# A change to a kernel

A Trainium2 kernel in Tile. Each change is traced through the code before it is run; then its result is given, and at the end why.

## The inputs

From the reference program:

~~~python
D_MODEL = 1024
BATCH = 1
SEQ = 128
DEPTH = 1
DEC_BATCH = 1
DEC_SEQ = 1024
PAST_LEN = 128
GRID_W = 64
MIX_WIDTH = D_MODEL
LRU_WIDTH = MIX_WIDTH // 2
LRU_BLOCKS = 8
LRU_BLOCK_W = LRU_WIDTH // LRU_BLOCKS
LRU_CONV_WIDTH = 4
LRU_CONV_PAD_LEFT = 2
LRU_C = 8.0
RET_WIDTH = MIX_WIDTH - LRU_WIDTH
RET_HEADS = 4
RET_HEAD_DIM = RET_WIDTH // RET_HEADS
RET_CHUNK = 128
IN_WIDTH = 2 * LRU_WIDTH + 4 * RET_WIDTH
FFN_HIDDEN = ((8 * D_MODEL // 3 + 127) // 128) * 128
FFN_CONV_WIDTH = 3
N_MOD = 6
EPS = 1e-6
kernel_name = 'hymba_rglru_retention_convffn_dit_step'
~~~

The reference program's inputs, by name, type and shape:

~~~text
x_prompt: float32 [1, 128, 1024]
x_sample: float32 [1, 1024, 1024]
state_lru_fw: float32 [1, 1, 512]
state_lru_bw: float32 [1, 1, 512]
state_ret_fw: float32 [1, 1, 4, 128, 128]
state_ret_bw: float32 [1, 1, 4, 128, 128]
c: float32 [1, 1024]
c_ctx: float32 [1024]
norm1_w: float32 [1, 1024]
w_mod: float32 [1, 1024, 6144]
b_mod: float32 [1, 6144]
w_in: float32 [1, 1024, 3072]
lru_conv_w: float32 [1, 4, 512]
lru_conv_b: float32 [1, 512]
lru_wa_fw: float32 [1, 8, 64, 64]
lru_ba_fw: float32 [1, 512]
lru_wx_fw: float32 [1, 8, 64, 64]
lru_bx_fw: float32 [1, 512]
lru_lambda_fw: float32 [1, 512]
lru_wa_bw: float32 [1, 8, 64, 64]
lru_ba_bw: float32 [1, 512]
lru_wx_bw: float32 [1, 8, 64, 64]
lru_bx_bw: float32 [1, 512]
lru_lambda_bw: float32 [1, 512]
ret_decay_fw: float32 [1, 4]
ret_decay_bw: float32 [1, 4]
ret_gn_w: float32 [1, 512]
w_out: float32 [1, 1024, 1024]
norm2_w: float32 [1, 1024]
ffn_w_gate: float32 [1, 1024, 2816]
ffn_w_up: float32 [1, 1024, 2816]
ffn_conv_w: float32 [1, 3, 3, 2816]
ffn_conv_b: float32 [1, 2816]
ffn_w_down: float32 [1, 2816, 1024]
final_norm_w: float32 [1024]
~~~

## The kernel

This version passes the check below. Parts that the changes do not touch are left out, as marked.

~~~python
import numpy as np
import concourse.bass as bass
import concourse.tile as tile
from concourse import mybir
F32 = mybir.dt.float32
F32R = mybir.dt.float32r
BF16 = mybir.dt.bfloat16
AF = mybir.ActivationFunctionType
ALU = mybir.AluOpType
MUL, ADD, SUB = ALU.mult, ALU.add, ALU.subtract
D = 1024
T = 1152
NB = 3
BW = 384
NT = 9
KD = 8
LW = 512
FH = 2816
NF = 22
EPS = 1e-6
U = T
# ... lines 22 to 33 stand in the diff
        self.v, self.i = views, -1
    def __call__(self):
        self.i += 1
        return self.v[self.i % len(self.v)]
def body(tc, I, O):
    nc = tc.nc
    V, S, G, PE, Q = nc.vector, nc.scalar, nc.gpsimd, nc.tensor, nc.sync
    from contextlib import ExitStack
    ctx = ExitStack()
    with ctx:
# ... lines 44 to 47 left out
        dp = ctx.enter_context(tc.tile_pool(name="dp", bufs=1, space=bass.MemoryType.DRAM))
        ps = pp.tile([128, 8, 512], F32, name="ps")
        ysc = dp.tile([NT, KD, 128, 128], F32, name="ysc")
        x2sc = dp.tile([NT, 128, D], F32, name="x2sc")
        rvec = dp.tile([2, 4, 128], F32, name="rvec")
        tvec = dp.tile([4, 256], F32, name="tvec")
        mrow = dp.tile([2, 2, D], F32, name="mrow")
        def new(n):
            uid[0] += 1
            return cp_.tile([128, n], F32, name="c%d" % uid[0])
        uid = [0]
        ident, par = new(128), new(NP)
        silu_c, Ac1, Bc1, Ac2, Bc2 = (new(16) for _ in range(5))
# ... lines 61 to 67 stand in the diff
            return wp.tile([128, 1024], F32R, name="wh", tag="wh", bufs=3)
        def wl():
            return wp.tile([128, 1024], F32R, name="wl", tag="wl", bufs=3)
        def wg():
            return wp.tile([128, 1024], F32, name="wg", tag="g", bufs=2)
        def wt():
            return wp.tile([128, 1024], F32, name="wt", tag="wt", bufs=2)
        def ht_(n=U, dt=F32R, name="h"):
            return hp.tile([128, n], dt, name=name, tag="h")
        pj = tc.tile_pool(name="pj", bufs=1)
        pq = pj.__enter__()
        def u_(name, n=U, dt=F32):
            return pq.tile([128, n], dt, name=name, tag="u", bufs=NU)
        def t_(name, n, bufs):
# ... lines 82 to 89 stand in the diff
            return ps[:, b0:b0 + NB, 0:BW]
        gb = Rot([0, 3])
        sbk = Rot([6, 7])
        def mm(out, l, r, start, stop):
            PE.matmul(out, l, r, start=start, stop=stop, skip_group_check=True)
        after = None
        def prep(src, n=1024, new=None):
            with tc.high_priority(offset=PREP):
                raw, h, l = (a()[:, :n] for a in new or (wr, wh, wl))
                with tc.issue_after(after) if after else ExitStack():
                    Q.dma_start(raw, src)
# ... lines 101 to 113 stand in the diff
            S.dma_start(row, I["crow"][:, c * D:(c + 1) * D])
            S.activation(row, row, AF.Silu)
            G.partition_broadcast(dst, row)
# ... lines 117 to 141 stand in the diff
        def x_norm(t):
            ss, rs = stat[:, t:t + 1], stat[:, 16 + t:17 + t]
            if t < DSQ:
                S.activation(mj(), xt[t], AF.Square, accum_out=ss)
            else:
                V.scalar_tensor_tensor(mj(), xt[t], 1.0, xt[t], MUL, MUL, accum_out=ss)
            V.tensor_scalar(ss, ss, 1.0 / D, EPS, MUL, ADD)
            G.tensor_tensor(rs, ss, mh[:, 0:1], ALU.pow)
            if t < XS:
                V.tensor_scalar(xt[t], xt[t], rs, None, MUL)
            else:
# ... lines 153 to 161 stand in the diff
            na, y, s, s2, p = (sm[:, 16 * i:16 * i + 16] for i in range(1, 6))
            V.tensor_scalar(na, lamdec, -1.0, None, MUL)
            V.tensor_tensor(na, na, lamdec, ALU.min)
            G.tensor_tensor(y, ecol[:, 0:16], na, ALU.pow)
            V.tensor_scalar(s, y, 2.0, None, ADD)
# ... lines 167 to 170 left out
            for n in (13, 11, 9, 7, 5, 3):
                V.scalar_tensor_tensor(p, p, 1.0 / n, s2, ADD, MUL)
            V.scalar_tensor_tensor(p, p, 1.0, s, ADD, MUL)
            V.tensor_scalar(na, lamdec, -1.0, 0.0, MUL, ALU.max)
            V.scalar_tensor_tensor(p, p, 2.0, na, MUL, ADD)
            V.tensor_scalar(negsp, p[:, 0:8], -8.0, None, MUL)
            V.tensor_scalar(halfsp, p[:, 0:8], 4.0, None, MUL)
            return p
# ... lines 179 to 277 stand in the diff
        V.tensor_copy(vec[:, 8:12], rcol[:, 0:4])
        V.tensor_copy(vec[:, 12:16], rcol[:, 16:20])
        b = sbk()
        PE.transpose(ps[0:16, b, 0:128], vec, ident)
        vrow = t_("so", 128, 1)
        V.tensor_copy(vrow[0:16, :], ps[0:16, b, 0:128])
        for i in range(2):
            Q.dma_start(tvec[:, i * 128:(i + 1) * 128], vrow[4 * i:4 * i + 4, :])
            Q.dma_start(rvec[i], vrow[8 + 4 * i:12 + 4 * i, :])
        def mtile(i, kind, c):
            if i in early:
                return early[i]
# ... lines 290 to 300 stand in the diff
                v = gcol[:, 8 * c:8 * c + 8]
                V.tensor_tensor(v, v, pc(P_BG + 8 * g, 8), ADD)
            b = sbk()
            PE.transpose(ps[0:16, b, 0:128], gcol, ident)
            S.activation(grow[0:16, 0:128], ps[0:16, b, 0:128], AF.Copy)
            Q.dma_start(mrow[g].rearrange("c (k n) -> (c k) n", n=128), grow[0:16, 0:128])
        todo = [(m, k) for m in (1, 2, 3) for k in range(KD)]
        def mod_step():
            if not todo:
                return
            m, k = todo.pop(0)
            with tc.high_priority(offset=PREP):
                mod_bg(m, k, (Bc2, Ac2, gcol)[m - 1], crow, mj(), wg(), True)
            if m == 1:
# ... lines 315 to 322 stand in the diff
            cw = [pc(P_CW + 4 * j + c) for j in range(4)]
            for j in (0, 1, 3):
                for lo, hi in ((0, 128), (128, T)):
                    s, e = (lo + 2 - j, hi) if j < 2 else (lo, hi - 1)
                    V.scalar_tensor_tensor(xc[:, s:e], lx[:, s + j - 2:e + j - 2], cw[j], xc[:, s:e], MUL, ADD)
            xh, xl = u_("xh", dt=F32R), u_("xl", dt=F32R)
            S.activation(xh, xc, AF.Copy)
            V.tensor_tensor(xl, xc, xh.bitcast(F32), SUB)
            yield
            gw = [a.rearrange("p (g m) -> p g m", m=128) for a in wgt]
            def gate(i, dst):
                g = gb()
                gemm_T(g, (gw[0][:, i, :], gw[1][:, i, :]), [xh], [xl])
                S.activation(b3(dst), psg(g), AF.Sigmoid, bias=pc(P_GB + 4 * i + c))
            bufs = []
            for d in range(2):
                bufs.append((u_("P"), u_("Q")))
# ... lines 340 to 342 left out
            for d in range(2):
                P, Qq = bufs[d]
                Tt = u_("T")
                ns, hs = negsp[:, 4 * d + c:4 * d + c + 1], halfsp[:, 4 * d + c:4 * d + c + 1]
                h0 = pc(P_H0 + 4 * d + c)
                S.activation(Tt, P, AF.Tanh, scale=hs)
                S.activation(P, P, AF.Exp, scale=ns)
                V.tensor_tensor(Qq, Qq, xc, MUL)
                V.scalar_tensor_tensor(Tt, P, 1.0, Tt, ADD, MUL)
                V.scalar_tensor_tensor(P, Tt, 2.0, Tt, SUB, MUL)
                S.activation(P, P, AF.Sqrt, scale=-1.0)
                V.tensor_scalar(Tt, Tt, -1.0, 1.0, MUL, ADD)
                V.tensor_tensor(Qq, Qq, P, MUL)
                if d == 0:
                    V.tensor_tensor_scan(P[:, 0:128], Tt[:, 0:128], Qq[:, 0:128], 0.0, MUL, ADD)
                    V.tensor_tensor_scan(P[:, 128:], Tt[:, 128:], Qq[:, 128:], h0, MUL, ADD)
                    V.tensor_copy(nlru[:, c:c + 1], P[:, 0:1])
                else:
                    V.tensor_tensor_scan(P[:, 0:128][:, ::-1], Tt[:, 0:128][:, ::-1], Qq[:, 0:128][:, ::-1],
                                         0.0, MUL, ADD)
                    V.tensor_tensor_scan(P[:, 128:][:, ::-1], Tt[:, 128:][:, ::-1], Qq[:, 128:][:, ::-1],
                                         h0, MUL, ADD)
                    V.tensor_copy(nlru[:, 4 + c:5 + c], P[:, 127:128])
            Pf, Pb = bufs[0][0], bufs[1][0]
            V.tensor_tensor(Pf, Pf, Pb, ADD)
            yield
            gl, = mtile(4 + c, "l", c)
            V.tensor_tensor(Pf, Pf, gl, MUL)
            Q.dma_start(ysc[:, 2 * c].rearrange("t p i -> p t i"), Pf.rearrange("p (t i) -> p t i", i=128))
            yield
        def ret(h):
            RK, = mtile(12 + h, "k", h)
# ... lines 375 to 381 stand in the diff
            for i in range(2):
                Q.dma_start(msk[:, 128 * (i + 1):128 * (i + 2)], rvec[i, h:h + 1].to_broadcast([128, 128]))
            mT, hf, hb = (msk[:, i * 128:(i + 1) * 128] for i in range(3))
# ... lines 385 to 418 stand in the diff
            RG, = mtile(20 + h, "g", h)
            yield
            for blk in range(3):
                b = sbk()
                for i in range(3):
                    t = 3 * blk + i
                    mm(ps[:, b, i * 128:(i + 1) * 128], tl(RK, t), tl(RQ, t), True, True)
                am, qf, qb = t_("am", BW, 1), t_("qf", BW, 1), t_("qb", BW, 1)
                r3 = lambda v: v.rearrange("p (c n) -> p c n", n=128)
                V.tensor_tensor(r3(am), r3(ps[:, b, 0:BW]), bc(mT[:, ::-1]), MUL)
                qs = RQ[:, blk * BW:(blk + 1) * BW]
# ... lines 430 to 436 stand in the diff
                    o = ps[:, bo, i * 128:(i + 1) * 128]
# ... lines 438 to 458 stand in the diff
                for i in range(3):
                    st = bnst[:, 6 * i:6 * i + 6]
                    V.bn_stats(st, ps[:, bo, i * 128:(i + 1) * 128])
                    V.bn_aggr(bnag[:, 2 * i:2 * i + 2], st)
                var, rstd = gsc[:, 0:3], gsc[:, 3:6]
                V.tensor_scalar(var, ag[:, :, 1], EPS, None, ADD)
                G.tensor_tensor(rstd, var, mh[:, 0:3], ALU.pow)
                for i in range(3):
                    V.tensor_scalar(tl(on, i), ps[:, bo, i * 128:(i + 1) * 128], bnag[:, 2 * i:2 * i + 1],
                                    rstd[:, i:i + 1], SUB, MUL)
                b = sbk()
                for i in range(3):
                    PE.transpose(ps[:, b, i * 128:(i + 1) * 128], tl(on, i), ident)
                sl = slice(blk * BW, (blk + 1) * BW)
                V.scalar_tensor_tensor(RG[:, sl], ps[:, b, 0:BW], pc(P_GN + h), RG[:, sl], MUL, MUL)
# ... lines 474 to 490 stand in the diff
        h2 = [fp.tile([128, KD, U], F32R, name="h2%d" % i) for i in range(2)]
        h2h, h2l = ([v[:, k, :] for k in range(KD)] for v in h2)
        woh = [ht_(D, name="woh") for _ in range(KD)]
        wol = [ht_(D, name="wol") for _ in range(KD)]
        Y = {}
        def y_load(t, part):
            if part == 0:
                Y[t] = (wh(), wl())
            y, (h, l) = wr(), Y[t]
            sl = slice(0, 768) if part == 0 else slice(768, 1024)
            ks = slice(0, 6) if part == 0 else slice(6, 8)
            Q.dma_start(y[:, sl].rearrange("p (k i) -> p k i", i=128), ysc[t, ks].rearrange("k p i -> p k i"))
            S.activation(h[:, sl], y[:, sl], AF.Copy)
            V.tensor_tensor(l[:, sl], y[:, sl], h[:, sl].bitcast(F32), SUB)
        def wo_prep(k):
            raw = wr()
            Q.dma_start(raw, I["wout"][k])
            S.activation(woh[k], raw, AF.Copy)
            G.tensor_tensor(wol[k], raw, woh[k].bitcast(F32), SUB)
        def nat(pair, xh, xl, w_h, w_l, first, last, hs=(0, 1)):
            for h in hs:
                for i, (a, w) in enumerate(((xh, w_h), (xh, w_l), (xl, w_h))):
                    mm(ps[:, pair + h, :], a, w[:, h * 512:(h + 1) * 512], first and i == 0, last and i == 2)
        def y_mm(t, k, pair):
            h, l = Y[t]
            sl = slice(k * 128, (k + 1) * 128)
            nat(pair, h[:, sl], l[:, sl], woh[k], wol[k], k == 0, k == KD - 1)
        def post(t, pair):
            xv = wr()
            Q.dma_start(xv, I["x"][t * 128:(t + 1) * 128])
            tm = wt()
            c = 0 if t == 0 else 1
            V.tensor_tensor(tm.rearrange("p (h n) -> p h n", h=2), ps[:, pair:pair + 2, :],
                            g1[c].rearrange("p (h n) -> p h n", h=2), MUL)
            V.tensor_tensor(xv, xv, tm, ADD)
            Q.dma_start(x2sc[t], xv)
            ss, rs = stat[:, t:t + 1], stat[:, 16 + t:17 + t]
            S.activation(tm, xv, AF.Square, accum_out=ss)
# ... lines 529 to 531 left out
            ht = fp.tile([128, KD, 128], F32, name="ht", tag="ht")
            for q in range(2):
# ... lines 534 to 537 left out
                for i in range(4):
                    k = 4 * q + i
                    S.activation(ht[:, k], ps[:, b, i * 128:(i + 1) * 128], AF.Identity,
                                 bias=Bc2[:, 8 * c + k:8 * c + k + 1], scale=Ac2[:, 8 * c + k:8 * c + k + 1])
# ... lines 542 to 571 left out
        acc = [ht_(D, F32, "acc") for t in range(NT)]
        A = [(ht_(name="ah"), ht_(name="al")) for _ in range(2)]
        gr, cvs = ht_(dt=F32, name="gr"), [ht_(dt=F32, name="cva") for _ in range(2)]
        rs3 = lambda v: v[:, 128:].rearrange("p (r c) -> p r c", c=64)
        def ffn_gate(n):
            cva = cvs[n % 2]
            w = prep(I["wffn"][n, 0])
            g = 0
            gemm_T(g, w, h2h, h2l)
            S.activation(b3(cva), psg(g), AF.Identity, bias=pc(P_FB + n), scale=pc(P_FW + 9 * n + 4))
            S.activation(b3(gr), psg(g), AF.Copy)
            gs, cs = rs3(gr), rs3(cva)
            for j in range(9):
                dr, dc = j // 3 - 1, j % 3 - 1
                if dr == 0 and dc == 0:
                    continue
                wt = pc(P_FW + 9 * n + j)
                rl, rh, cl, ch = max(0, -dr), 16 - max(0, dr), max(0, -dc), 64 - max(0, dc)
                o = cs[:, rl:rh, cl:ch]
                V.scalar_tensor_tensor(o, gs[:, rl + dr:rh + dr, cl + dc:ch + dc], wt, o, MUL, ADD)
                if dr == 0:
                    o = cva[:, max(0, -dc):128 - max(0, dc)]
                    V.scalar_tensor_tensor(o, gr[:, max(0, dc):128 - max(0, -dc)], wt, o, MUL, ADD)
            S.activation(cva, cva, AF.Gelu_apprx_tanh)
        def ffn_up(n):
            cva = cvs[n % 2]
            w = prep(I["wffn"][n, 1])
            g = 3
            gemm_T(g, w, h2h, h2l)
            with tc.high_priority(offset=150):
                V.tensor_tensor(b3(cva), b3(cva), psg(g), MUL)
            ah, al = A[n % 2] if n < NF - 1 else (h2h[0], h2l[0])
            S.activation(ah, cva, AF.Copy)
            V.tensor_tensor(al, cva, ah.bitcast(F32), SUB)
            return ah, al
        pf = Rot([6, 3, 0, 6, 3, 6, 0, 6, 0])
        AA = {}
        def down_mm(t, pair, n, w, first, last, hs=(0, 1)):
            ah, al = AA[n]
            sl = slice(t * 128, (t + 1) * 128)
            nat(pair, ah[:, sl], al[:, sl], w[0], w[1], first, last, hs)
        def hv(v):
            return v.rearrange("p (h n) -> p h n", h=2)
        def ffn_down(n):
            w = prep(I["wdown"][n])
            for t in range(NT):
                pair = pf()
                down_mm(t, pair, n, w, True, True)
                if n == 0:
                    V.tensor_copy(hv(acc[t]), ps[:, pair:pair + 2, :])
                else:
# ... lines 623 to 679 stand in the diff
    col = lambda a, n: np.asarray(a).reshape(n, 128).T
    d = {}
    d["x"] = np.concatenate([f["x_prompt"][0], f["x_sample"][0]], 0)
    par = np.zeros((128, NP), np.float32)
    def put(o, a):
        par[:, o:o + a.shape[1]] = a
    put(P_N1, col(f["norm1_w"][0], 8))
    put(P_N2, col(f["norm2_w"][0], 8))
    put(P_CW, col(f["lru_conv_w"][0], 16))
    put(P_CB, col(f["lru_conv_b"][0], 4))
    for i, n in enumerate(("lru_ba_fw", "lru_bx_fw", "lru_ba_bw", "lru_bx_bw")):
        put(P_GB + 4 * i, col(f[n][0], 4))
    for i, s in enumerate(("fw", "bw")):
# ... lines 693 to 696 left out
    bm = f["b_mod"][0].reshape(6, D)
    for i, m in enumerate((1, 0, 3, 4)):
        put(P_BM + 8 * i, col(bm[m], 8))
    put(P_FW, f["ffn_conv_w"][0].reshape(9, NF, 128).transpose(2, 1, 0).reshape(128, 9 * NF))
    put(P_FB, col(f["ffn_conv_b"][0], NF))
# ... lines 702 to 705 left out
    for i, m in enumerate((2, 5)):
        put(P_BG + 8 * i, col(bm[m], 8))
    put(P_C, np.stack([col(f["c_ctx"], 8), col(f["c"][0], 8)], 2).reshape(128, 16))
    d["par"] = par
    d["ident"] = np.eye(128, dtype=np.float32)
    wm = f["w_mod"][0].reshape(D, 6, 8, 128).transpose(1, 2, 3, 0)
    d["wm"] = wm[[1, 3, 4, 2, 5]]
    d["wms"] = f["w_mod"][0].reshape(8, 128, 6, 8, 128)[:, :, 0].transpose(2, 1, 0, 3).reshape(8, 128, 1024)
    d["wms"] = np.stack([wm[0][k] if k in DVE_SHIFT else d["wms"][k] for k in range(8)])
    d["crow"] = np.concatenate([f["c_ctx"], f["c"][0]]).reshape(1, 2 * D)
    d["win"] = f["w_in"][0].reshape(8, 128, 24, 128).transpose(2, 1, 0, 3).reshape(24, 128, 1024)
    d["wfirst"] = d["win"][list(FIRST)].reshape(4, 128, 4, 2, 128).transpose(2, 1, 3, 0, 4).reshape(4, 128, 1024)
    wg = np.zeros((4, 128, 4, 128), np.float32)
# ... lines 719 to 731 left out
def kernel(**inputs):
# ... lines 733 to 736 left out
    I = {n: nc.dram_tensor("in_" + n, a.shape, mybir.dt.from_np(a.dtype), kind="ExternalInput").ap()
         for n, a in arrays.items()}
    O = {n: nc.dram_tensor("out_" + n, s, F32, kind="ExternalOutput").ap() for n, s in _OUTS.items()}
# ... lines 740 to 746 left out
~~~

## The check

Each version is built for the chip and then run in the instruction-level simulator with its race detector on. The run must end, and the outputs must be finite and agree with the reference within bounds. A version can fail by a data race, a semaphore race, a deadlock, NaN or inf, wrong values, a read of memory that it has not written, or a refusal by the build. The simulator fills memory that was never written with NaN and refuses most reads of bytes that still belong to an earlier tile. Tile gives a tile its slot at its first write; tiles of one tag take their slots in the order in which the code first writes them, while other ready work may be reordered; a deadlock over slots is found when the kernel is built. The race detector takes semaphore waits and drains, with what follows from them, as order. Queue order serves between TensorE's matmuls and transposes, except in the row-tile case below; on another engine it does not order a compute instruction's write after an earlier compute instruction's read, whatever the distance. It also counts as data races, when nothing orders them, two engines on one PSUM bank and 32-partition quadrant, reads included; two matmuls from different row tiles of one tiling mode into one bank and quadrant; and two Pool instructions in which different Q7 cores both read or both write the same 16 partitions, the cores being counted from each operand's start partition. A wait on an engine's compute instruction covers its earlier compute instructions. Most reads of SBUF or PSUM bytes last written under another tensor's name are refused, padding included.

## Change 1, to the kernel above

~~~diff
--- before.py
+++ after.py
@@ -22,12 +22,17 @@
 P_N1, P_N2, P_CW, P_CB, P_GB, P_LAM, P_H0, P_GN = 0, 8, 16, 32, 36, 52, 385, 68
 P_BM, P_FW, P_FB, P_NE, P_DL, P_C, P_BG = 72, 104, 302, 324, 352, 353, 369
 NP = 393
-AFTER = 'm7'
-SEQ = 'w0 m1 m2 w1 m3 m4 w2 m5 w3 m6 x3 x4 m7 x5'
-RC, XS, BA = (0, 1), 9, True
+AFTER = 'x2'
+SEQ = 'm0 x4 x5 w0 m1 m2 w1 m3 x6 m4 w2 m5 m6 w3 m7 e x7 x8 x0 x1 x2'
+RC, XS, BO = (1, 6), 9, (1, 2, 0)
 WARM, NU, DSQ, M0 = 12, 14, 9, 6
-DVE_SHIFT = (1, 4, 6)
-ORDER = ['LRLRRLRLRR', 'LRLLRRRRRL', 'LRRLLRRRLR', 'LRRRRRRLLL']
+XN, HLP, C0, CD, ET = ((0, 6), (1, 3)), (2, 1, 1), 8, 1, 5
+PA, PB = (), (0,2,4,6)
+SHL = {(0, 4): (0,), (0, 5): (1,), (0, 6): (2,), (0, 7): (3,), (1, 0): (4,), (1, 1): (5,), (1, 2): (6,), (1, 3): (7,)}
+TORD = (1, 2, 3, 0, 4, 5, 6, 7, 8)
+DVE_SHIFT = (0, 1, 2, 3, 4, 5, 6, 7)
+ORDER = ("L0 R0 L0 R0 R0 L0 R0 R0 L0 R0 L1 R1 R1 L1 R1 R1 L1 R1 R1 L1 "
+         "R2 R2 L2 R2 R2 L2 R2 R2 L2 R3 R3 R3 R3 L3 R3 R3 L3 L2 L3 L3")
 FIRST = (0, 12, 16, 8)
 class Rot:
     def __init__(self, views):
@@ -61,7 +66,7 @@
         rcol, ecol = new(28), new(28)
         negsp, halfsp = new(8), new(8)
         stat, mh = new(32), new(8)
-        nlru, b1c, gcol = new(8), new(16), new(16)
+        nlru, b1c, gcol, mc = new(8), new(16), new(16), new(56)
         def wr():
             return wp.tile([128, 1024], F32, name="wr", tag="wr", bufs=4)
         def wh():
@@ -82,8 +87,8 @@
             return pq.tile([128, n], F32, name=name, tag=name, bufs=bufs)
         def pc(o, n=1):
             return par[:, o:o + n]
-        hh = [ht_(name="hh") for _ in range(KD)]
-        hl = [ht_(name="hl") for _ in range(KD)]
+        hh = [ht_(U + 2, name="hh") for _ in range(KD)]
+        hl = [ht_(U + 2, name="hl") for _ in range(KD)]
         def b3(v):
             return v.rearrange("p (b n) -> p b n", b=NB)
         def psg(b0):
@@ -101,13 +106,16 @@
                 S.activation(h, raw, AF.Copy)
                 G.tensor_tensor(l, raw, h.bitcast(F32), SUB)
             return h, l
-        def gemm_T(b0, w, xh, xl, blks=(0, 1, 2), ks=None):
+        def cols(b, shift):
+            return slice(b * BW, (b + 1) * BW) if not shift else slice(0 if b == 0 else 2 + b * BW, 2 + (b + 1) * BW)
+        def gemm_T(b0, w, xh, xl, shift=False):
             h, l = (a.rearrange("p (k m) -> p k m", m=128) for a in w)
             nk = len(xh)
-            for k in ks or range(nk):
+            for k in range(nk):
                 for i, (a, x) in enumerate(((h, xh), (h, xl), (l, xh))):
-                    for j, b in enumerate(blks):
-                        mm(ps[:, b0 + j, :BW], a[:, k, :], x[k][:, b * BW:(b + 1) * BW],
+                    for b in range(NB):
+                        o = slice(2 if shift and b else 0, BW + 2 if shift else BW)
+                        mm(ps[:, b0 + b, o], a[:, k, :], x[k][:, cols(b, shift)],
                            k == 0 and i == 0, k == nk - 1 and i == 2)
         def silu_row(c, dst, new):
             row = new()[0:1, :]
@@ -117,25 +125,24 @@
             return dst
         xt, msc, msh = {}, {}, {}
         def x_load(t):
-            xt[t] = wg() if t < 2 else wr() if t == 2 else u_("xt", D)
+            n = len(xt)
+            xt[t] = u_("xt", D) if 3 <= n < 6 or n == 8 else wg() if n % 6 < 2 else wr()
             return Q.dma_start(xt[t], I["x"][t * 128:(t + 1) * 128])
         def mod_load(k):
-            msc[k], msh[k] = u_("msc", D), u_("msh", D)
-            Q.dma_start(msc[k], I["wm"][0, k])
-            return Q.dma_start(msh[k], I["wms"][k])
+            msc[k] = u_("msc", D)
+            return Q.dma_start(msc[k], I["wm"][0, k])
+        def shift_load(k):
+            msh[k] = wr()
+            return S.dma_start(msh[k], I["wms"][k])
         crow = [wt() for c in range(2)]
         zero = t_("msk", BW, 1)
         V.memset(zero, 0.0)
         for _ in range(WARM):
             mm(ps[:, 0, :BW], zero[:, 0:128], zero, True, True)
         S.dma_start(par, I["par"])
-        for c in range(2):
-            silu_row(c, crow[c], lambda: u_("row", D))
+        silu_row(1, crow[1], lambda: u_("row", D))
         S.dma_start(ident, I["ident"])
-        x_load(0)
-        mod_load(0)
-        x_load(1)
-        x_load(2)
+        x_load(3 * BO[0])
         V.memset(ecol, float(np.e))
         V.memset(mh, -0.5)
         S.activation(silu_c, pc(P_C, 16), AF.Silu)
@@ -153,9 +160,6 @@
                 S.activation(xt[t], xt[t], AF.Copy, scale=rs)
         def mj():
             return pq.tile([128, D], BF16, name="mj")
-        with tc.high_priority(offset=300):
-            for t in range(3):
-                x_norm(t)
         def decays():
             sm = t_("am", BW, 1)
             lamdec = pc(P_LAM, 16)
@@ -179,99 +183,132 @@
         p = decays()
         def cond(v, k):
             return v.rearrange("p (c k) -> p c k", c=2)[:, :, k]
-        def mod_dot(dst, k, raw, rows, junk, pin=False):
-            for c in range(2):
-                i = V.scalar_tensor_tensor(junk if c == 0 else raw, raw, 1.0, rows[c], MUL, MUL,
+        def mod_dot(dst, k, raw, rows, junk, pin=False, cs=(1, 0), pool=()):
+            for c in cs:
+                if c in pool:
+                    G.tensor_tensor(raw, raw, rows[c], MUL)
+                    S.activation(raw, raw, AF.Copy, accum_out=dst[:, 8 * c + k:8 * c + k + 1])
+                    continue
+                i = V.scalar_tensor_tensor(junk if c == 1 else raw, raw, 1.0, rows[c], MUL, MUL,
                                            accum_out=dst[:, 8 * c + k:8 * c + k + 1])
-                if pin and c == 0:
+                if pin and c == 1:
                     tc.keep_in_program_order(i)
         V.tensor_scalar(b1c[:, 0:8], pc(P_BM, 8), 1.0, None, ADD)
         V.tensor_scalar(b1c[:, 8:16], pc(P_BM + 24, 8), 1.0, None, ADD)
         tb4 = Rot([4, 5, 6, 7])
-        def front(k, blk):
-            if blk == 0 and k not in DVE_SHIFT:
+        def scale(k, c):
+            mod_dot(Ac1, k, msc[k], crow, mj(), cs=(c,), pool=(0,) if k in PA else ())
+            a = Ac1[:, 8 * c + k:8 * c + k + 1]
+            V.tensor_scalar(a, a, b1c[:, k:k + 1], pc(P_N1 + k), ADD, MUL)
+        def shift(k):
+            if k in DVE_SHIFT:
+                mod_dot(Bc1, k, msh[k], crow, mj(), pool=(0,) if k in PB else ())
+                sh = cond(Bc1, k)
+            else:
                 b = tb4()
                 for j in range(KD):
                     mm(ps[0:2, b, 0:128], silu_c[:, 2 * j:2 * j + 2], msh[k][:, j * 128:(j + 1) * 128], j == 0, j == 7)
                 row = t_("sf", 128, 2)
                 S.activation(row[0:2, :], ps[0:2, b, 0:128], AF.Copy)
-            if blk == 0:
-                mod_dot(Ac1, k, msc[k], crow, mj())
-                V.tensor_scalar(cond(Ac1, k), cond(Ac1, k), b1c[:, k:k + 1], pc(P_N1 + k), ADD, MUL)
-                if k in DVE_SHIFT:
-                    mod_dot(Bc1, k, msh[k], crow, mj())
+                b = tb4()
+                PE.transpose(ps[:, b, 0:2], row[0:2, :], ident[0:2, 0:2])
+                sh = ps[:, b, 0:2]
+            bm = pc(P_BM + 8 + k)
+            S.activation(hh[k][:, 0:2], sh, AF.Identity, bias=bm)
+            V.scalar_tensor_tensor(hl[k][:, 0:2], sh, bm, hh[k][:, 0:2].bitcast(F32), ADD, SUB)
+        def front(k, i):
+            blk = BO[i]
+            if i == 0:
+                scale(k, 1)
             bt = tb4()
-            for i in range(3):
-                PE.transpose(ps[:, bt, i * 128:(i + 1) * 128], xt[3 * blk + i][:, k * 128:(k + 1) * 128], ident)
-            if blk == 0:
-                sh = cond(Bc1, k)
-                if k not in DVE_SHIFT:
-                    b = tb4()
-                    PE.transpose(ps[:, b, 0:2], row[0:2, :], ident[0:2, 0:2])
-                    sh = ps[:, b, 0:2]
-                if BA:
-                    S.activation(cond(Bc1, k), sh, AF.Identity, bias=pc(P_BM + 8 + k))
+            for j in range(3):
+                PE.transpose(ps[:, bt, j * 128:(j + 1) * 128], xt[3 * blk + j][:, k * 128:(k + 1) * 128], ident)
+            o = 2 + blk * BW
+            for c, lo, hi in ((0, 0, 128), (1, 128, BW)) if blk == 0 else ((1, 0, BW),):
+                sc = Ac1[:, 8 * c + k:8 * c + k + 1]
+                h = hh[k][:, o + lo:o + hi]
+                a = S.activation(h, ps[:, bt, lo:hi], AF.Copy, scale=sc)
+                with tc.issue_after(a.ins):
+                    for j in SHL.get((i, k), ()):
+                        shift_load(j)
+                if (k % 2 if HLP[i] == 2 else HLP[i]):
+                    if c == 0 or blk:
+                        th = t_("kb", BW, 2)
+                    S.activation(th[:, lo:hi], ps[:, bt, lo:hi], AF.Copy, scale=sc)
+                    G.tensor_tensor(hl[k][:, o + lo:o + hi], th[:, lo:hi], h.bitcast(F32), SUB)
                 else:
-                    V.tensor_scalar(cond(Bc1, k), sh, pc(P_BM + 8 + k), None, ADD)
-            th = t_("kb", BW, 2)
-            o = blk * BW
-            for c, lo, hi in ((0, 0, 128), (1, 128, BW)) if blk == 0 else ((1, 0, BW),):
-                be, sc = (v[:, 8 * c + k:8 * c + k + 1] for v in (Bc1, Ac1))
-                S.activation(hh[k][:, o + lo:o + hi], ps[:, bt, lo:hi], AF.Identity, bias=be, scale=sc)
-                if blk == 0:
-                    S.activation(th[:, lo:hi], ps[:, bt, lo:hi], AF.Identity, bias=be, scale=sc)
-                else:
-                    V.tensor_scalar(th[:, lo:hi], ps[:, bt, lo:hi], sc, be, MUL, ADD)
-            sl = slice(o, o + BW)
-            (G if blk == 0 else V).tensor_tensor(hl[k][:, sl], th, hh[k][:, sl].bitcast(F32), SUB)
-        def m_evac(kind, c, dst):
-            def f(src, lo, hi):
-                d = b3(dst[0])[:, lo:hi]
-                if kind == "x":
-                    S.activation(d, src, AF.Identity, bias=pc(P_CB + c), scale=pc(P_CW + 8 + c))
-                    S.activation(b3(dst[1])[:, lo:hi], src, AF.Copy)
-                elif kind == "k":
-                    S.activation(d, src, AF.Copy, scale=128.0 ** -0.5)
-                else:
-                    S.activation(d, src, {"l": AF.Gelu_apprx_tanh, "g": AF.Silu}.get(kind, AF.Copy))
-            return f
+                    V.scalar_tensor_tensor(hl[k][:, o + lo:o + hi], ps[:, bt, lo:hi], sc, h.bitcast(F32), MUL, SUB)
+            if i == 0 and k == ET:
+                for dst in [d for v in early.values() for d in v]:
+                    V.tensor_copy(dst[:, 0:1], Ac1[:, 8 + k:9 + k])
+            if i == 0 and 0 <= k - CD < C0:
+                scale(k - CD, 0)
+            if i == 1:
+                if k >= C0:
+                    scale(k, 0)
+                shift(k)
+        def m_const(i, kind, c, src):
+            d = mc[:, 2 * i:2 * i + 2]
+            S.activation(d, src, AF.Copy, scale=128.0 ** -0.5 if kind == "k" else 1.0)
+            if kind != "x":
+                return [d]
+            e = mc[:, 48 + 2 * c:50 + 2 * c]
+            V.tensor_scalar(e, d, pc(P_CW + 8 + c), pc(P_CB + c), MUL, ADD)
+            return [e, d]
+        def m_func(kind, c):
+            f = {"l": AF.Gelu_apprx_tanh, "g": AF.Silu}.get(kind, AF.Identity)
+            sc = 128.0 ** -0.5 if kind == "k" else 1.0
+            return ((f, pc(P_CW + 8 + c)), (f, 1.0)) if kind == "x" else ((f, sc),)
         PREP = 0
         wf = []
         def wf_load(p):
             wf.append(prep(I["wfirst"][p], new=None if p < 3 else [lambda dt=dt: u_("wf", D, dt) for dt in (F32, F32R, F32R)]))
         def gemm_first(k, blk):
             h, l = (v.rearrange("p (k j m) -> p k j m", k=2, j=4)[:, k % 2] for v in wf[k // 2])
-            sl = slice(blk * BW, (blk + 1) * BW)
+            sl = cols(blk, True)
             for j in range(4):
                 for i, (w, x) in enumerate(((h, hh), (h, hl), (l, hh))):
-                    mm(ps[:, j, :BW], w[:, j], x[k][:, sl], k == 0 and i == 0, k == KD - 1 and i == 2)
+                    mm(ps[:, j, 2 if blk else 0:BW + 2], w[:, j], x[k][:, sl], k == 0 and i == 0, k == KD - 1 and i == 2)
+        early = {}
         for a in SEQ.split():
-            ld = {"w": wf_load, "m": mod_load, "x": x_load}[a[0]](int(a[1]))
+            if a == "e":
+                for i, kind in zip(FIRST, "xkvq"):
+                    early[i] = [u_(kind + "0") for _ in range(2 if kind == "x" else 1)]
+                continue
+            ld = {"w": wf_load, "m": mod_load, "s": shift_load, "x": x_load}[a[0]](int(a[1]))
             after = ld.ins if a == AFTER else after
+        with tc.high_priority(offset=300):
+            for j in range(3):
+                x_norm(3 * BO[0] + j)
         front(0, 0)
-        early = {}
-        for blk in range(3):
+        silu_row(0, crow[0], lambda: u_("row", D))
+        evac = []
+        for n, blk in enumerate(BO):
             for k in range(KD):
                 if k < KD - 1:
-                    front(k + 1, blk)
-                elif blk < 2:
-                    front(0, blk + 1)
+                    front(k + 1, n)
+                elif n < 2:
+                    front(0, n + 1)
                 gemm_first(k, blk)
-                if (blk, k) == (0, 6):
-                    for t in range(3, NT):
-                        if t not in xt:
-                            x_load(t)
-                        x_norm(t)
-                if (blk, k) == RC:
+                if (n, k) in XN:
+                    for j in range(3):
+                        x_norm(3 * BO[n + 1] + j)
+                if (n, k) == RC:
                     ne = pc(P_NE, 28).rearrange("p (i h) -> p i h", h=4)
                     rc = rcol.rearrange("p (i h) -> p i h", h=4)
                     V.scalar_tensor_tensor(rc[:, 0:3], ne[:, 0:3], -1.0, p[:, None, 8:12].to_broadcast([128, 3, 4]), MUL, MUL)
                     V.scalar_tensor_tensor(rc[:, 3:7], ne[:, 3:7], -1.0, p[:, None, 12:16].to_broadcast([128, 4, 4]), MUL, MUL)
-                    G.tensor_tensor(rcol, ecol, rcol, ALU.pow)
+                    tc.keep_in_program_order(G.tensor_tensor(rcol, ecol, rcol, ALU.pow))
             for j, (i, kind) in enumerate(zip(FIRST, "xkvq")):
-                if blk == 0:
-                    early[i] = [u_(kind + "0") for _ in range(2 if kind == "x" else 1)]
-                m_evac(kind, 0, early[i])(ps[:, j:j + 1, :BW], blk, blk + 1)
+                cs = m_const(i, kind, 0, ps[:, j, 0:2]) if blk == 0 else None
+                for e, (dst, (f, sc)) in enumerate(zip(early[i], m_func(kind, 0))):
+                    if blk:
+                        ev = S.activation(dst[:, blk * BW:(blk + 1) * BW], ps[:, j, 2:BW + 2], AF.Copy, scale=sc)
+                    else:
+                        S.activation(dst[:, 0:128], ps[:, j, 2:130], f, bias=cs[e][:, 0:1], scale=sc)
+                        S.activation(dst[:, 128:BW], ps[:, j, 130:BW + 2], f, bias=cs[e][:, 1:2], scale=sc)
+                        V.tensor_scalar(dst[:, BW:], dst[:, BW:], cs[e][:, 1:2], None, ADD)
+            evac.append(ev.ins)
         vec = t_("sf", 128, 2)[:, 0:16]
         V.tensor_scalar(vec[:, 0:4], rcol[:, 4:8], pc(P_DL), None, ADD)
         V.tensor_copy(vec[:, 4:8], rcol[:, 12:16])
@@ -290,11 +327,15 @@
             dst = [u_(kind) for _ in range(2 if kind == "x" else 1)]
             w = prep(I["win"][i])
             g = gb()
-            gemm_T(g, w, hh, hl)
-            m_evac(kind, c, dst)(psg(g), 0, 3)
+            gemm_T(g, w, hh, hl, True)
+            cs = m_const(i, kind, c, ps[:, g, 0:2])
+            for e, (d, (f, sc)) in enumerate(zip(dst, m_func(kind, c))):
+                S.activation(b3(d), ps[:, g:g + NB, 2:BW + 2], f, bias=cs[e][:, 1:2], scale=sc)
+                S.activation(d[:, 0:128], ps[:, g, 2:130], f, bias=cs[e][:, 0:1], scale=sc)
             return dst
         def mod_bg(m, k, dst, rows, junk, raw, pin=False):
-            Q.dma_start(raw, I["wm"][m, k])
+            with tc.issue_after(after) if after and m < 4 else ExitStack():
+                Q.dma_start(raw, I["wm"][m, k])
             mod_dot(dst, k, raw, rows, junk, pin)
         def mod_gate(g, grow):
             for c in range(2):
@@ -315,8 +356,6 @@
                 V.tensor_scalar(cond(Bc2, k), cond(Bc2, k), pc(P_BM + 16 + k), None, ADD)
             elif m == 2:
                 V.tensor_scalar(cond(Ac2, k), cond(Ac2, k), b1c[:, 8 + k:9 + k], pc(P_N2 + k), ADD, MUL)
-            elif k == 7:
-                mod_gate(0, t_("so", 128, 1))
         def lru(c):
             wgt = prep(I["wgate"][c], 512)
             xc, lx = mtile(c, "x", c)
@@ -375,7 +414,7 @@
             yield
             RV, = mtile(16 + h, "v", h)
             yield
-            RKF, RVN, RSB = (u_(n) for n in ("rkf", "rvn", "rsb"))
+            RVN, RSB, RSF = (u_(n) for n in ("rvn", "rsb", "rsf"))
             msk = t_("msk", BW, 1)
             tv = tvec[h:h + 1, :]
             Q.dma_start(msk[:, 0:128], bass.AP(tensor=tv.tensor, offset=tv.offset, ap=[[1, 128], [1, 128]]))
@@ -385,34 +424,46 @@
             bc = lambda a: a[:, None, :].to_broadcast([128, 3, 128])
             tf, tb = rcol[:, 4 + h:5 + h], rcol[:, 20 + h:21 + h]
             gf, gbk = rcol[:, 8 + h:9 + h], rcol[:, 24 + h:25 + h]
-            SB = RSB.rearrange("p (c e) -> p c e", e=128)
+            SB, SF = (v[:, 0:1024].rearrange("p (c e) -> p c e", e=128) for v in (RSB, RSF))
             Q.dma_start(SB[:, 7], I["sret"][1, h])
-            sf = t_("sf", 128, 2)
-            Q.dma_start(sf, I["sret"][0, h])
+            Q.dma_start(SF[:, 0], I["sret"][0, h])
             tl = lambda v, t: v[:, t * 128:(t + 1) * 128]
             for blk in (2, 1, 0):
                 b = sbk()
                 for i in range(3):
                     PE.transpose(ps[:, b, i * 128:(i + 1) * 128], tl(RK, 3 * blk + i), ident)
-                kb = t_("kb", BW, 2)
+                kb, kf = t_("kb", BW, 2), t_("qf", BW, 1)
                 S.activation(kb, ps[:, b, 0:BW], AF.Copy, scale=tb)
-                S.activation(RKF[:, blk * BW:(blk + 1) * BW], ps[:, b, 0:BW], AF.Copy, scale=tf)
+                S.activation(kf, ps[:, b, 0:BW], AF.Copy, scale=tf)
                 b = sbk()
                 for i in range(3):
                     PE.transpose(ps[:, b, i * 128:(i + 1) * 128], tl(RV, 3 * blk + i), ident)
                 S.activation(RVN[:, blk * BW:(blk + 1) * BW], ps[:, b, 0:BW], AF.Copy)
-                for t in (3 * blk + 2, 3 * blk + 1, 3 * blk):
-                    c = t - 1
-                    if c == 0:
-                        continue
-                    b = sbk()
-                    mm(ps[:, b, 0:128], tl(kb, t % 3), tl(RVN, t), True, True)
+                ts = range(3 * blk, min(3 * blk + 3, 8))
+                bb, bf = sbk(), sbk()
+                for i in range(3):
+                    if 3 * blk + i != 1:
+                        mm(ps[:, bb, i * 128:(i + 1) * 128], tl(kb, i), tl(RVN, 3 * blk + i), True, True)
+                for t in ts:
+                    mm(ps[:, bf, t % 3 * 128:t % 3 * 128 + 128], tl(kf, t % 3), tl(RVN, t), True, True)
+                for i in (2, 1, 0):
+                    c = 3 * blk + i - 1
+                    kv = ps[:, bb, i * 128:(i + 1) * 128]
                     if c > 0:
-                        V.scalar_tensor_tensor(SB[:, c - 1], SB[:, c], gbk, ps[:, b, 0:128], MUL, ADD)
-                    else:
+                        V.scalar_tensor_tensor(SB[:, c - 1], SB[:, c], gbk, kv, MUL, ADD)
+                    elif c < 0:
                         so = t_("so", 128, 1)
-                        V.tensor_copy(so, ps[:, b, 0:128])
+                        V.tensor_copy(so, kv)
                         Q.dma_start(O["nret_bw"][h], so)
+                lo = max(ts[0], 1)
+                S.activation(SF[:, lo:ts[-1] + 1], ps[:, bf, lo % 3 * 128:(ts[-1] % 3 + 1) * 128].rearrange(
+                    "p (c e) -> p c e", e=128), AF.Copy)
+                if blk == 0:
+                    so = t_("so", 128, 1)
+                    S.activation(so, ps[:, bf, 0:128], AF.Copy)
+                    Q.dma_start(O["nret_fw"][h], so)
+            for c in range(7):
+                V.scalar_tensor_tensor(SF[:, c + 1], SF[:, c], gf, SF[:, c + 1], MUL, ADD)
             yield
             RQ, = mtile(8 + h, "q", h)
             yield
@@ -430,7 +481,6 @@
                 V.tensor_tensor(r3(qf), r3(qs), bc(hf), MUL)
                 V.tensor_tensor(r3(qb), r3(qs), bc(hb), MUL)
                 bo = sbk()
-                bk = None
                 for i in range(3):
                     t = 3 * blk + i
                     c = t - 1
@@ -438,21 +488,7 @@
                     mm(o, tl(am, i), tl(RVN, t), True, c < 0)
                     if c >= 0:
                         mm(o, tl(qb, i), SB[:, c], False, False)
-                        mm(o, tl(qf, i), sf, False, True)
-                    if c == 7:
-                        continue
-                    if bk is None:
-                        bk = sbk()
-                    kv = ps[:, bk, i * 128:(i + 1) * 128]
-                    mm(kv, tl(RKF, t), tl(RVN, t), True, True)
-                    if c >= 0:
-                        s_new = t_("sf", 128, 2)
-                        V.scalar_tensor_tensor(s_new, sf, gf, kv, MUL, ADD)
-                        sf = s_new
-                    else:
-                        so = t_("so", 128, 1)
-                        V.tensor_copy(so, kv)
-                        Q.dma_start(O["nret_fw"][h], so)
+                        mm(o, tl(qf, i), SF[:, c], False, True)
                 on = t_("kb", BW, 2)
                 bnst, bnag, gsc = t_("bnst", 18, 2), t_("bnag", 6, 2), t_("gsc", 6, 2)
                 ag = bnag.rearrange("p (c n) -> p c n", n=2)
@@ -474,17 +510,17 @@
                 Q.dma_start(ysc[3 * blk:3 * blk + 3, 2 * h + 1].rearrange("t p i -> p t i"),
                             RG[:, sl].rearrange("p (t i) -> p t i", i=128))
             yield
-        for c in range(4):
-            L, R = lru(c), ret(c)
-            PREP = 500 if c else 100
-            for i, g in enumerate(ORDER[c]):
-                next(L if g == "L" else R)
-                if 10 * c + i >= M0:
-                    mod_step()
-                if 4 not in early:
-                    early[4] = mtile(4, "l", 0)
+        gens = {"LR"[i] + str(c): f(c) for c in range(4) for i, f in enumerate((lru, ret))}
+        for i, g in enumerate(ORDER.split()):
+            PREP = 500 if i >= 10 else 100
+            next(gens[g])
+            if i >= M0:
+                mod_step()
+            if 4 not in early:
+                early[4] = mtile(4, "l", 0)
         assert not todo
         Q.dma_start(O["nlru"], nlru)
+        mod_gate(0, t_("so", 128, 1))
         g1 = [wg(), wg()]
         pj.__exit__(None, None, None)
         fp = ctx.enter_context(tc.tile_pool(name="fp", bufs=1))
@@ -623,57 +659,79 @@
                     with tc.high_priority(offset=150):
                         V.tensor_tensor(hv(acc[t]), hv(acc[t]), ps[:, pair:pair + 2, :], ADD)
         ffn_gate(0)
-        for n in range(NF):
+        AA[0] = ffn_up(0)
+        ffn_gate(1)
+        ffn_down(0)
+        ffn_gate(2)
+        AA[1] = ffn_up(1)
+        for n in range(2, NF):
             if n + 1 < NF:
                 ffn_gate(n + 1)
-            if 0 < n < NF - 2:
+            if n < NF - 2:
                 ffn_down(n - 1)
             AA[n] = ffn_up(n)
-            if n == 1:
+            if n == 2:
                 crow2 = [silu_row(c, wt(), wr) for c in range(2)]
-            if 2 <= n < 10:
-                mod_bg(4, n - 2, gcol, crow2, fp.tile([128, D], BF16, name="mj2", tag="ht"), wr())
-            if n == 10:
+            if 3 <= n < 11:
+                mod_bg(4, n - 3, gcol, crow2, fp.tile([128, D], BF16, name="mj2", tag="ht"), wr())
+            if n == 11:
                 mod_gate(1, wt())
                 g2 = [wg(), wg()]
                 for c in range(2):
                     Q.dma_start(g2[c], mrow[1, c:c + 1].to_broadcast([128, D]))
         fnw = wt()
         Q.dma_start(fnw, I["fnw"].to_broadcast([128, D]))
-        last = [prep(I["wdown"][n]) for n in range(NF - 3, NF)]
-        def out_tile(t, halves):
-            c = 0 if t == 0 else 1
+        def last_prep(n, h, l, fold):
+            raw = wr()
+            Q.dma_start(raw, I["wdown"][n])
+            if fold:
+                V.tensor_tensor(raw, raw, g2[1], MUL)
+            S.activation(h, raw, AF.Copy)
+            (G if fold else V).tensor_tensor(l, raw, h.bitcast(F32), SUB)
+            return h, l
+        def x2_add(t):
+            x2 = wr()
+            Q.dma_start(x2, x2sc[t])
+            G.tensor_tensor(acc[t], acc[t], g2[0 if t == 0 else 1], MUL)
+            G.tensor_tensor(acc[t], acc[t], x2, ADD)
+        def out_tile(t, w):
             pair = pf()
-            w = D // halves
+            halves = 1 if t < NT - 1 else 2
             ss, rs = stat[:, t:t + 1], stat[:, 16 + t:17 + t]
             part = stat[:, 30:32]
             for h in range(halves):
                 for i in range(3):
-                    down_mm(t, pair, NF - 3 + i, last[i], i == 0, i == 2, (0, 1) if halves == 1 else (h,))
-                sl = slice(h * w, (h + 1) * w)
+                    down_mm(t, pair, NF - 3 + i, w[i], i == 0, i == 2, (0, 1) if halves == 1 else (h,))
+                sl = slice(0, D) if halves == 1 else slice(h * 512, (h + 1) * 512)
                 p = ps[:, pair:pair + 2, :] if halves == 1 else ps[:, pair + h:pair + h + 1, :]
                 v = lambda a: a[:, sl].rearrange("p (h n) -> p h n", n=512)
-                tm = wr()
                 with tc.high_priority(offset=150):
-                    V.tensor_tensor(v(tm), p, v(g2[c]), MUL)
-                V.tensor_tensor(acc[t][:, sl], acc[t][:, sl], tm[:, sl], ADD)
-                S.activation(tm[:, sl], acc[t][:, sl], AF.Square, accum_out=ss if halves == 1 else part[:, h:h + 1])
+                    if t == 0:
+                        tm = wr()
+                        V.tensor_tensor(v(tm), p, v(g2[0]), MUL)
+                        V.tensor_tensor(acc[t], acc[t], tm, ADD)
+                    else:
+                        V.tensor_tensor(v(acc[t]), v(acc[t]), p, ADD)
+                S.activation(cvs[0][:, sl], acc[t][:, sl], AF.Square,
+                             accum_out=ss if halves == 1 else part[:, h:h + 1])
             if halves > 1:
                 V.tensor_tensor(ss, part[:, 0:1], part[:, 1:2], ADD)
             V.tensor_scalar(ss, ss, 1.0 / D, EPS, MUL, ADD)
             G.tensor_tensor(rs, ss, mh[:, 0:1], ALU.pow)
             dst = O["yp"] if t == 0 else O["ys"][(t - 1) * 128:t * 128]
             for h in range(halves):
-                sl = slice(h * w, (h + 1) * w)
+                sl = slice(0, D) if halves == 1 else slice(h * 512, (h + 1) * 512)
                 V.scalar_tensor_tensor(acc[t][:, sl], acc[t][:, sl], rs, fnw[:, sl], MUL, MUL)
                 Q.dma_start(dst[:, sl], acc[t][:, sl])
-        for t in range(NT):
-            x2 = wr()
-            Q.dma_start(x2, x2sc[t])
-            G.tensor_tensor(acc[t], acc[t], g2[0 if t == 0 else 1], MUL)
-            G.tensor_tensor(acc[t], acc[t], x2, ADD)
-        for t in range(NT):
-            out_tile(t, 1 if t < NT - 1 else 2)
+        last = [last_prep(n, wh(), wl(), True) for n in range(NF - 3, NF)]
+        tiles = TORD
+        for t in tiles[:4]:
+            x2_add(t)
+        last0 = [last_prep(NF - 3 + i, h2h[1 + i][:, :D], h2l[1 + i][:, :D], False) for i in range(3)]
+        for t in tiles[4:]:
+            x2_add(t)
+        for t in tiles:
+            out_tile(t, last if t else last0)
 _OUTS = {"yp": (128, D), "ys": (1024, D), "nlru": (128, 8), "nret_fw": (4, 128, 128), "nret_bw": (4, 128, 128)}
 def _pack(inputs):
     f = {k: np.asarray(v, dtype=np.asarray(v).dtype) for k, v in inputs.items()}
~~~

### Trace

1. Hunks in order.
 - Constants: `BO = (1, 2, 0)`, `C0 = 8`, `CD = 1`, `ET = 5`, and all eight k in `DVE_SHIFT`.
 - `mc` is a new [128,56] tile; `hh`/`hl` grow to 1154 columns.
 - `gemm_T` and `gemm_first` gain two shift columns.
 - `x_load`, `mod_load` and `shift_load` use tags u, g and wr.
 - `mod_dot` takes `cs` and `pool`; `front` is split into `scale`, `shift` and evacuation.
 - `m_const`/`m_func` replace `m_evac`; `early` is allocated at "e".
 - `mod_gate(0)` moves behind the generators.
 - `ret` has the new `RSF` and two kv banks.
 - The generator order is flattened; the FFN tail is reordered and `last`/`last0` weights appear.

2. Matmul shapes. With `shift`, b=0 takes `cols` 0:386 into `o` 0:386; b=1 takes 386:770 into 2:386; b=2 takes 770:1154 into 2:386. Widths are 386, 384 and 384, each under the 512 columns of one bank. `x[k]` has U+2 = 1154 columns, so the last slice ends exactly at the tile's end. The unshifted call for `[xh], [xl]` keeps 0:384. Shapes agree.

3. Constants of the projection. `m_const` uses `mc[:, 2*i:2*i+2]`; i reaches 23, giving 46:48. The x pair uses 48+2c:50+2c, ending at 56 for c=3. In blk 0, columns 0:2 of each bank are written by `gemm_first` before they are read. For blk 1 and 2 the evacuation is a scaled copy, and `dst[:, BW:]` gets the second constant later. FIRST holds only x, k, v and q, all linear, so adding late is exact algebra.

4. Slots of tag u (14). First writes in code order: row for c=1, msc0-3, xt6, msc4-6, three wf tiles, msc7, xt7, xt8, xt2, row for c=0, five early tiles. Row 1 frees after its broadcast and the wf raw after its split, leaving 8 + 4 + 2 = 14 live. Can row 0 ever get a slot? Each msc waits for `crow[0]`, but xt6 needs only the transposes of `front(k, 1)`, which use `Ac1[:, 8+k]` and banks 4-7. The single mj slot is not a block either, since `x_norm(6..8)` writes it before `shift(0)` does. So xt6 frees, row 0 proceeds, and the msc tiles follow. The wait is long, but no cycle is visible.

5. Tag wr (4): xt5, three raws, then msh0-7. msh4 waits for msh0, whose c=0 part waits for `crow[0]`, which step 4 reaches. `SHL` only names i of 0 and 1, where the c loop makes one trip, so each shift is loaded once.

6. Who writes `Ac1`? `scale(k, c)` writes only column 8c+k. For c=1, `if i == 0: scale(k, 1)` runs for k=0..7, giving columns 8..15. For c=0 there are two sites:
 - `if i == 0 and 0 <= k - CD < C0: scale(k - CD, 0)`;
 - `if k >= C0: scale(k, 0)` under `i == 1`.

 By hand at i=0: k=0 gives -1, no call. k=1 gives `scale(0, 0)`. k=4 gives `scale(3, 0)`. k=7 gives `scale(6, 0)`.

7. Is there an eighth trip? `front(0, 0)` runs once, then `if k < KD - 1: front(k + 1, n)` gives k=1..7; at k=7 the `elif` gives `front(0, n + 1)`, where i is 1. No call has k=8. At the second site k is at most 7 and C0 is 8, so it never fires. Thus `scale(7, 0)` is never called, and `Ac1[:, 7:8]` gets neither the dot product nor the tensor_scalar.

8. Is column 7 written elsewhere? `Ac1` comes from `new(16)`, with no memset printed. The ET line reads `Ac1[:, 13:14]` and writes early tiles. `mod_step` writes Bc2, Ac2 and gcol. The old `cond(Ac1, k)` write of both columns is removed. The omitted sections hold other phases; no printed line fills it.

9. Who reads it? `front(7, 2)` runs at n=2, k=6 with `blk = BO[2] = 0`. Its first trip (c=0, lo=0, hi=128) takes `sc = Ac1[:, 7:8]` and issues `S.activation(h, ps[:, bt, 0:128], AF.Copy, scale=sc)`, then the same scale into `th`. With NaN in the unwritten word, `hh[7][:, 2:130]` becomes NaN, and so does `hl[7]` there. `gemm_first(7, 0)` contracts over them, making columns 2:130 of banks 0-3 NaN, evacuated into `dst[:, 0:128]` for x, k, v and q. The prompt tile of every projection follows, and so does `yp`.

10. Could the failure be the refusal of another tile's bytes? `Ac1` lives among the constants made by `new`, not in a rotating tag, and its tile has real writers for other columns. Nothing printed puts an earlier tile on those bytes, so the fill value is what the scale operand delivers.

11. Shift arithmetic. `cond(Bc1, k)` is the pair of columns k and 8+k. Both are filled by `mod_dot` with cs=(1, 0): the c=1 trip goes to junk, and the c=0 trip overwrites raw afterwards. `shift(k)` runs for all eight k at i=1, unlike the c=0 scale. For k in PB, the Pool operands raw and crow are both SBUF, as GpSimd requires.

12. Retention. For blk 2, `ts` is 6,7, and SF[:,6:8] comes from columns 0:256. For blk 0, lo=1 takes 128:384 into SF[:,1:3]. The chain c=0..6 starts from the DMA'd SF[:,0] and reads slices already filled. In bank bb the skipped region is i=1 of blk 0, which is c=0 and is not read. Each region is one complete start/stop matmul, so clearing the bank's bits loses no sum.

13. Tail. `last0` writes `h2h[1..3]` and `h2l[1..3]` after `ffn_up(21)` has read them; A for n=21 sits in index 0, so `AA[21]` stays intact. `AA[19]` and `AA[20]` use A[1] and A[0]. Scaled weights serve t=1..8, and t=0 multiplies by `g2[0]` separately. `TORD` names every tile once.

14. Weighing. The missing `scale(7, 0)` is fixed by the Python loops and occurs on every schedule. The slot pressure of step 4 is only a possible trouble at build, and a release path was found. The first failure expected is a NaN through the k=7 prompt scale; the same defect could be labelled a never-written read, but NaN fill makes non-finite data the likelier report.

Verdict before the run: it produces NaN or inf (chance of passing: 4 in 100).

### Result

The version read memory that it had not written, or went out of bounds.

~~~text
RuntimeError: Attempt to read data for sbuf tensor c4_78 (id: 9) accessed memory that's uninitialized
~~~

## Trying a fix

Step 7 found it: `c4` in the message is the fourth `new` tile, `Ac1`, whose column 7 lacks `scale(7, 0)`. `C0 = 8` with `CD = 1` skips k=7 at both sites. `C0 = 7` sends it to i=1; `CD = 0` would need `crow[0]` before `silu_row(0, ...)`.

~~~diff
--- before.py
+++ after.py
@@ -27,5 +27,5 @@
 RC, XS, BO = (1, 6), 9, (1, 2, 0)
 WARM, NU, DSQ, M0 = 12, 14, 9, 6
-XN, HLP, C0, CD, ET = ((0, 6), (1, 3)), (2, 1, 1), 8, 1, 5
+XN, HLP, C0, CD, ET = ((0, 6), (1, 3)), (2, 1, 1), 7, 1, 5
 PA, PB = (), (0,2,4,6)
 SHL = {(0, 4): (0,), (0, 5): (1,), (0, 6): (2,), (0, 7): (3,), (1, 0): (4,), (1, 1): (5,), (1, 2): (6,), (1, 3): (7,)}
~~~

The i=0 site now covers k=0..6 and `front(7, 1)` adds k=7, before `front(7, 2)` reads it. New risk: `msc[7]` now also waits for `crow[0]`, so row 0 meets 14 live u tiles: eight msc, four xt, two wf. It must wait until the `front(k, 1)` transposes free xt6 to xt8, which need neither row 0 nor the early tiles. A slot deadlock is possible but unlikely; a later hidden fault is the other risk. Chance of passing: 79 in 100.

The patched version passed the check.

The run confirms that `C0 = 7` closes the unwritten read and that the longer wait of `msc[7]` brings no slot deadlock; the patched version was not run on a chip. The patch cures the fault: it adds the missing `scale(7, 0)`, and the `scale` calls for c=0 and k=0..6 stay where they were. It drops no part of the change.

## Why change 1 failed

The rule comes from the check: every word that an instruction reads as a scale operand must have been written, and other columns of the same tile do not count. Before the change, `front(k, 0)` ran `mod_dot` over both c and then the `cond(Ac1, k)` write, so one call filled both columns. On a chip the k=7 prompt columns would be scaled by leftover bytes instead of the computed modulation (not run).

The trace in hindsight. The cause was found, but the manner of failure was forecast wrongly: non-finite data was expected, while the simulator refused the read itself. Steps 6 to 9 decided it, above all the count in step 7.

Step 10 is false: "the fill value is what the scale operand delivers"; the read was refused as uninitialized. Step 14's "non-finite data the likelier report" falls with it, as does the NaN chain of step 9 as an event in this run.

Step 4 is false in "Each msc waits for `crow[0]`": in the failing version msc7 has only its c=1 reader, so seven wait. In the patched version all eight do.

Both versions got past the build, and the patched version passed with the longer wait as well, which settles step 4's doubt about a slot deadlock. Step 8 left omitted sections open. The message names the tile and not the column, but the pass after only `scale(7, 0)` was added agrees that none of them fills column 7 before the read.

To carry over. When a per-index computation is split between loop phases by lag and count constants, list the indices each phase really reaches and check that their union covers every column read later, the last one in particular.
